# A change to a kernel

A Trainium2 kernel in Tile. Each change is traced through the code before it is run; then its result is given, and at the end why.

## The inputs

From the reference program:

~~~python
D_MODEL = 1024
BATCH = 1
SEQ = 512
DEPTH = 1
CHUNK = 64
N_PREV_CHUNKS = 8
HEAD_DIM = 64
N_HEADS_A = 8
REL_CLIP = 128
N_HEADS_B = 8
N_KV_B = 2
N_IDX_HEADS = 8
IDX_DIM = 64
TOPK_MAX = 256
Q_BLOCK = 128
ROPE_THETA = 500000.0
ROT_DIM = HEAD_DIM // 4
D_FF = 2816
EPS = 1e-6
WIDTH_A = N_HEADS_A * HEAD_DIM
WIDTH_B = N_HEADS_B * HEAD_DIM
WIDTH_KV_B = N_KV_B * HEAD_DIM
SPLIT_SIZES = (WIDTH_A, WIDTH_A, WIDTH_A,
               WIDTH_B, WIDTH_KV_B, WIDTH_KV_B,
               N_IDX_HEADS * IDX_DIM, IDX_DIM,
               N_IDX_HEADS,
               D_MODEL, D_MODEL)
D_IN = sum(SPLIT_SIZES)
N_MIXERS = 2
SB_HEADS = 16
SB_HEAD_DIM = D_MODEL // SB_HEADS
LRU_WIDTH = D_MODEL
LRU_BLOCKS = 16
LRU_BLOCK_W = LRU_WIDTH // LRU_BLOCKS
LRU_C = 8.0
CONV_W = 4
NORM_EPS = 1e-6
_drawn_inputs = setup_inputs
def setup_inputs(seed=0):
    out = dict(first_inputs(seed))
    for name, value in second_inputs(seed + 1).items():
        if name != "x":
            out[name + "_2"] = value
    return out
def setup_inputs(seed=0):
    import zlib
    import numpy as np
    out = dict(_drawn_inputs(seed))
    spreads = {}
    factors = {'n1_g': 4.362,
     'n2_g': 4.548,
     'rel_bias': 4.402,
     'n3_g': 6.512,
     'l0_ff1_norm_2': 6.249,
     'l0_mix_norm_2': 4.459,
     'l0_sb_q_norm_2': 8.0,
     'l0_sb_k_norm_2': 8.0,
     'l0_ff2_norm_2': 8.0}
    for name, (base, spread) in spreads.items():
        noise = np.random.default_rng([zlib.crc32(name.encode()), seed]).standard_normal(out[name].shape)
        drawn = base * np.exp(spread * noise) if base else spread * noise
        out[name] = __import__('jax').numpy.asarray(drawn.astype(out[name].dtype))
    for name, factor in factors.items():
        out[name] = (out[name] * factor).astype(out[name].dtype)
    return out
~~~

## The kernel

This version passes the check below.

~~~python
from contextlib import ExitStack
import numpy as np
import concourse.bass as bass
import concourse.tile as tile
from concourse import mybir
from concourse._compat import with_exitstack
F32 = mybir.dt.float32
F32R = mybir.dt.float32r
AF = mybir.ActivationFunctionType
OP = mybir.AluOpType
PSUM = bass.MemoryType.PSUM
P = 128
S = 512
D = 1024
KD = 8
DFF = 2816
NF = 22
EPS = 1e-6
NEG = -1e30
TAKEN = -3e38
T_QI, T_KI, T_QA, T_KA, T_QB, T_KB, T_GA, T_GB = 0, 4, 5, 9, 13, 17, 18, 26
N_T = 34
VCOLS = 648
VH = 324
G_N1, G_N2, G_N3, G_NF, G_F1, G_MX, G_F2 = range(7)
class Flow:
    def __init__(self):
        self.t = 0
        self.due = []
        self.dense = None
    def at(self, delay, fn):
        self.due.append((self.t + delay, fn))
    def fire(self):
        while True:
            now = [d for d in self.due if d[0] <= self.t]
            if not now:
                return
            self.due = [d for d in self.due if d[0] > self.t]
            for _, fn in now:
                fn()
    def pull(self, n):
        for _ in range(n):
            if self.dense is None or next(self.dense, 0) == 0:
                self.dense = None
                return False
            self.t += 1
            self.fire()
        return True
    def settle(self):
        while self.due:
            self.t += 1
            self.fire()
@with_exitstack
def block_kernel(ctx: ExitStack, tc: tile.TileContext, a, out):
    nc = tc.nc
    dve, act, pe, pool = nc.vector, nc.scalar, nc.tensor, nc.gpsimd
    consts = ctx.enter_context(tc.tile_pool(name="consts", bufs=1))
    wpool = ctx.enter_context(tc.tile_pool(name="wpool", bufs=3))
    slots = ctx.enter_context(tc.tile_pool(name="slots", bufs=NSLOT))
    small = ctx.enter_context(tc.tile_pool(name="small", bufs=8))
    psum = ctx.enter_context(tc.tile_pool(name="psum", bufs=8, space=PSUM))
    if MANUAL is not None:
        ctx.enter_context(tc.manual_schedule(**MANUAL))
    def sl(dt=F32):
        return slots.tile([P, S], dt, name="sl", tag="sl")
    def bank():
        return psum.tile([P, S], F32, name="ps", tag="ps")
    plan = []
    for n in range(2 * NF):
        plan.append((a["f1_in"][n], 1024))
    def out_chunks(w):
        for m in range(KD):
            for k0, nk in ((0, 8), (8, 8), (16, 6)):
                plan.append((w[m][:, k0 * P:(k0 + nk) * P], nk * P))
    def v_chunks(w, half):
        for c0, nk in ((0, 3), (3, 3), (6, 2)):
            plan.append((w[half][:, c0 * VH:(c0 + nk) * VH], nk * VH))
    def sv_chunks(half):
        for c in range(4):
            plan.append((a["sb_v"][half][:, c * 1024:(c + 1) * 1024], 1024))
    out_chunks(a["f1_out"])
    v_chunks(a["mix_v"], 0)
    for n in MIX_HEAD:
        plan.append((a["mix_t"][n], 1024))
    v_chunks(a["mix_v"], 1)
    for n in MIX_BODY:
        plan.append((a["mix_t"][n], 1024))
    for m in range(KD):
        plan.append((a["br"][m][:, :512], 512))
    for m in range(KD):
        plan.append((a["br"][m][:, 512:], 512))
    for m in range(KD):
        plan.append((a["w_out"][m], 1024))
    for n in range(2 * NF):
        plan.append((a["f2_in"][n], 1024))
    out_chunks(a["f2_out"])
    for n in range(2 * NF):
        plan.append((a["f3_in"][n], 1024))
    out_chunks(a["f3_out"])
    for kind, n in SB_ORDER:
        if kind == "v":
            sv_chunks(n)
        else:
            plan.append((a["sb_qk"][n], 1024))
            plan.append((a["sb_qk"][8 + n], 1024))
    for m in range(KD):
        plan.append((a["sb_o"][m], 1024))
    for n in range(2 * NF):
        plan.append((a["f4_in"][n], 1024))
    out_chunks(a["f4_out"])
    raws, ready, taken = [], [], [0]
    def load_ahead():
        while len(raws) < len(plan) and len(raws) < taken[0] + SPLIT_AHEAD + RAW_BUFS:
            src, n = plan[len(raws)]
            raw = wpool.tile([P, 1024], F32, name="wraw", tag="wraw", bufs=RAW_BUFS)
            nc.sync.dma_start(raw[:, :n], src)
            raws.append(raw)
    def split_ahead():
        while len(ready) < len(plan) and len(ready) < taken[0] + SPLIT_AHEAD:
            c = len(ready)
            raw, n = raws[c], plan[c][1]
            wh = wpool.tile([P, 1024], F32R, name="wh", tag="wh", bufs=SPLIT_AHEAD + 1)
            wl = wpool.tile([P, 1024], F32R, name="wl", tag="wl", bufs=SPLIT_AHEAD + 1)
            act.activation(wh[:, :n], raw[:, :n], AF.Copy)
            dve.tensor_tensor(wl[:, :n], raw[:, :n], wh[:, :n].bitcast(F32), op=OP.subtract)
            ready.append((wh, wl))
            raws[c] = None
            load_ahead()
    def weight(src, n):
        c = taken[0]
        assert str(plan[c][0]) == str(src) and plan[c][1] == n, (c, plan[c], src)
        got = ready[c]
        ready[c] = None
        taken[0] = c + 1
        load_ahead()
        return got
    def split(x):
        h = sl(F32R)
        l = sl(F32R)
        act.activation(h, x, AF.Copy)
        dve.tensor_tensor(l, x, h.bitcast(F32), op=OP.subtract)
        return h, l
    def mm3(ps, wh, wl, xh, xl, start, stop):
        pe.matmul(ps, wh, xh, start=start, stop=False)
        pe.matmul(ps, wh, xl, start=False, stop=False)
        pe.matmul(ps, wl, xh, start=False, stop=stop)
    x = [consts.tile([P, S], F32, name=f"x{k}") for k in range(KD)]
    gains = consts.tile([P, 58], F32, name="gains")
    nc.scalar.dma_start(gains, a["gains"])
    raw0 = None
    for k in range(KD):
        (nc.scalar if k % 2 else nc.sync).dma_start(x[k], a["x"][k])
        if k == 1:
            load_ahead()
    cmat = consts.tile([P, 4 * P], F32, name="cmat")
    nc.scalar.dma_start(cmat, a["cmat"])
    ones = cmat[:, 0:P]
    ident = cmat[:, P:2 * P]
    later = cmat[:, 2 * P:3 * P]
    halves = cmat[:, 3 * P:4 * P]
    act.preload_act_table_set("natural_log_exp_and_others")
    def gain(n, k):
        return gains[:, n * 8 + k:n * 8 + k + 1]
    epst = consts.tile([P, 1], F32, name="epst")
    dve.memset(epst, EPS)
    def rsqrt(out_t, ps, scale):
        y = sl()
        act.activation(y, ps, AF.Ln, scale=scale, bias=epst)
        act.activation(y, y, AF.Exp, scale=-0.5)
        t = sl()
        dve.scalar_tensor_tensor(t, y, -0.5 * scale, y, op0=OP.mult, op1=OP.mult)
        dve.scalar_tensor_tensor(t, ps, EPS / scale, t, op0=OP.add, op1=OP.mult)
        dve.scalar_tensor_tensor(out_t, t, 1.5, y, op0=OP.add, op1=OP.mult)
    class Norm:
        def __init__(self):
            self.acc = None
        def add(self, t, scale=1.0):
            if self.acc is None:
                self.acc = sl()
                act.activation(self.acc, t, AF.Square, scale=scale)
            else:
                sq = sl()
                act.activation(sq, t, AF.Square, scale=scale)
                dve.tensor_tensor(self.acc, self.acc, sq, op=OP.add)
        def total(self):
            ps = bank()
            pe.matmul(ps, ones, self.acc, start=True, stop=True)
            return ps
        def rstd(self):
            ps = self.total()
            act.preload_act_table_set("natural_log_exp_and_others")
            r = sl()
            rsqrt(r, ps, 1.0 / D)
            return r
    def scaled_split(t, g):
        h = sl(F32R)
        l = sl(F32R)
        act.activation(h, t, AF.Copy, scale=g)
        dve.scalar_tensor_tensor(l, t, g, h.bitcast(F32), op0=OP.mult, op1=OP.subtract)
        return h, l
    def proj(ps, src, n, xs, k0=0, total=KD):
        wh, wl = weight(src, n)
        nk = n // P
        for k in range(nk):
            c = slice(k * P, (k + 1) * P)
            mm3(ps, wh[:, c], wl[:, c], xs[k0 + k][0], xs[k0 + k][1], k0 + k == 0, k0 + k == total - 1)
            if k == nk - 1:
                split_ahead()
            yield 1
    def run(g):
        for _ in g:
            pass
    def ffn(xs, rstd, w_in, w_out, done, lag=2):
        hid = []
        rs = None
        wait = []
        def finish(pg, pu):
            g = sl()
            dve.tensor_tensor(g, pg, rs, op=OP.mult)
            act.activation(g, g, AF.Silu)
            dve.tensor_tensor(g, pu, g, op=OP.mult)
            hid.append(split(g))
        for f in range(NF):
            pg, pu = bank(), bank()
            run(proj(pg, w_in[2 * f], 1024, xs))
            run(proj(pu, w_in[2 * f + 1], 1024, xs))
            wait.append((pg, pu))
            if f == 0:
                rs = rstd()
            if f + 1 >= lag:
                for w in wait:
                    finish(*w)
                wait = []
        for m in range(KD):
            ps = bank()
            for k0, nk in ((0, 8), (8, 8), (16, 6)):
                run(proj(ps, w_out[m][:, k0 * P:(k0 + nk) * P], nk * P, hid, k0, NF))
            t = sl()
            dve.scalar_tensor_tensor(t, ps, 0.5, rs, op0=OP.mult, op1=OP.mult)
            dve.tensor_tensor(x[m], x[m], t, op=OP.add)
            done(m)
    norm = Norm()
    xs = []
    for k in range(KD):
        xs.append(scaled_split(x[k], gain(G_N1, k)))
        if k < 2:
            split_ahead()
    def rstd1():
        for k in range(KD):
            norm.add(x[k])
        return norm.rstd()
    later_r = consts.tile([P, P], F32R, name="later_r")
    dve.tensor_copy(later_r, later)
    ones_r = consts.tile([P, P], F32R, name="ones_r")
    dve.tensor_copy(ones_r, ones)
    cc = consts.tile([P, KD], F32, name="cc")
    dve.tensor_tensor(cc, gains[:, G_NF * 8:G_NF * 8 + 8], gains[:, G_F1 * 8:G_F1 * 8 + 8], op=OP.mult)
    qg = consts.tile([P, 1], F32, name="qg")
    dve.tensor_scalar(qg, gains[:, 56:57], 0.125, None, op0=OP.mult)
    adm = consts.tile([P, P], F32, name="adm")
    pool.memset(adm, 0.0)
    pool.memset(adm[0:64, 64:128], NEG)
    nrm2 = Norm()
    hs = []
    def done1(m):
        nrm2.add(x[m])
        hs.append(scaled_split(x[m], gain(G_N2, m)))
    ffn(xs, rstd1, a["f1_in"], a["f1_out"], done1, lag=3)
    F = Flow()
    cs = [sl(), sl()]
    nc.scalar.dma_start(cs[0], a["rope"][0])
    nc.scalar.dma_start(cs[1], a["rope"][1])
    turned = [sl(), sl()]
    for t in turned:
        pool.memset(t, 0.0)
    def column_of(r, out_c):
        pt = bank()
        for b in range(4):
            pe.transpose(pt[:, b * P:(b + 1) * P], r[:, b * P:(b + 1) * P], ident)
        for b in range(4):
            dve.tensor_copy(out_c[:, b:b + 1], pt[:, b * P:b * P + 1])
    rcol = consts.tile([P, 4], F32, name="rcol")
    state = {}
    T = {}
    def evac(ps, scale=1.0):
        t = sl()
        if scale == 1.0:
            dve.tensor_tensor(t, ps, state["r"], op=OP.mult)
        else:
            dve.scalar_tensor_tensor(t, ps, scale, state["r"], op0=OP.mult, op1=OP.mult)
        return t
    def rope(t, n):
        r = turned[0]
        turned.reverse()
        for b in (0, 64):
            nc.scalar.dma_start(r[b:b + 8, :], t[b + 8:b + 16, :])
            nc.scalar.dma_start(r[b + 8:b + 16, :], t[b:b + 8, :])
        def finish():
            u = sl()
            dve.tensor_tensor(u, r, cs[1], op=OP.mult)
            dve.tensor_tensor(t, t, cs[0], op=OP.mult)
            dve.tensor_tensor(t, t, u, op=OP.add)
            T[n] = t
        F.at(5, finish)
    def t_tile(n):
        ps = bank()
        yield from proj(ps, a["mix_t"][n], 1024, hs)
        def finish():
            scale = 0.125 if n < T_KI or T_QA <= n < T_KA or T_QB <= n < T_KB else 1.0
            t = evac(ps, scale)
            if n <= T_KI or T_QB <= n <= T_KB:
                F.at(2, lambda: rope(t, n))
            else:
                T[n] = t
        F.at(1, finish)
    vab = [sl() for _ in range(4)]
    vb = consts.tile([P, 4, 136], F32, name="vb")
    wsc = consts.tile([P, 4, 8], F32, name="wsc")
    def v_tile(half):
        pv = [bank() for _ in range(4)]
        for c0, nk in ((0, 3), (3, 3), (6, 2)):
            wh, wl = weight(a["mix_v"][half][:, c0 * VH:(c0 + nk) * VH], nk * VH)
            for b in range(4):
                for k in range(nk):
                    kk = c0 + k
                    hh, hl = hs[kk][0][:, b * P:(b + 1) * P], hs[kk][1][:, b * P:(b + 1) * P]
                    c = slice(k * VH, (k + 1) * VH)
                    pe.matmul(pv[b][:, :VH], hh, wh[:, c], start=kk == 0, stop=False)
                    pe.matmul(pv[b][:, :VH], hh, wl[:, c], start=False, stop=False)
                    pe.matmul(pv[b][:, :VH], hl, wh[:, c], start=False, stop=kk == KD - 1)
                if b == 3:
                    split_ahead()
                yield 1
        def finish():
            for b in range(4):
                r = rcol[:, b:b + 1]
                if half == 0:
                    dve.tensor_scalar(vb[:, b, :], pv[b][:, :136], r, None, op0=OP.mult)
                    dve.tensor_scalar(vab[b][:, :VH - 136], pv[b][:, 136:VH], r, None, op0=OP.mult)
                else:
                    dve.tensor_scalar(vab[b][:, VH - 136:], pv[b][:, :VH], r, None, op0=OP.mult)
            if half == 0:
                dve.tensor_scalar(wsc, vb[:, :, 128:136], 8.0 ** -0.5, None, op0=OP.mult)
        if half == 0:
            state["r"] = nrm2.rstd()
            F.at(6, lambda: column_of(state["r"], rcol))
            F.at(7, finish)
        else:
            F.at(1, finish)
    def head_dense():
        yield from v_tile(0)
        for n in MIX_HEAD:
            yield from t_tile(n)
    ga = {}
    oa, ob = [None] * 4, [None] * 4
    def body_dense():
        yield from v_tile(1)
        for n in MIX_BODY:
            yield from t_tile(n)
        for m in range(KD):
            ps = bank()
            yield from proj(ps, a["br"][m][:, :512], 512, oa, 0, 4)
            def finish(ps=ps, m=m):
                t = sl()
                act.copy(t, ps)
                ga[m] = t
            F.at(1, finish)
    bmask = [adm, None, None, None]
    def scores():
        rl = {}
        items = [(i, h) for i in (3, 2, 1) for h in range(8)]
        def add(i, h, t):
            n = (i + 1) * P
            dve.scalar_tensor_tensor(bmask[i][:, :n], t[:, :n], wsc[:, i, h:h + 1], bmask[i][:, :n],
                                     op0=OP.mult, op1=OP.add)
        prev = None
        for i, h in items:
            n = (i + 1) * P
            if h == 0:
                bmask[i] = sl()
                pool.memset(bmask[i][:, :n], 0.0)
                pool.memset(bmask[i][0:64, n - 64:n], NEG)
            hr = slice((h % 2) * 64, (h % 2) * 64 + 64)
            ps = bank()
            pe.matmul(ps[:, :n], T[T_QI + h // 2][hr, i * P:(i + 1) * P], T[T_KI][hr, :n], start=True, stop=True)
            t = sl()
            act.activation(t[:, :n], ps[:, :n], AF.Relu)
            if prev is not None:
                add(*prev)
            prev = (i, h, t)
            yield 1
        add(*prev)
        yield 1
    def topk():
        for i in (3, 2, 1):
            n = (i + 1) * P
            sc = bmask[i]
            for _ in range(16):
                m8 = small.tile([P, 8], F32, name="m8")
                dve.max(m8, sc[:, :n])
                yield 1
                dve.match_replace(sc[:, :n], m8, sc[:, :n], TAKEN)
                yield 1
            dve.tensor_scalar(sc[:, :n], sc[:, :n], 0.5 * TAKEN, NEG, op0=OP.is_gt, op1=OP.mult)
            yield 1
    def attention(heads, per_step):
        items = [(h, i) for h in range(len(heads)) for i in range(4)]
        live = {}
        pts = {}
        def front(h, i):
            q, kt, hr, v_of, add_of, emit = heads[h]
            n = (i + 1) * P
            ps = bank()
            pe.matmul(ps[:, :n], q()[hr, i * P:(i + 1) * P], kt()[hr, :n], start=True, stop=True)
            s = sl()
            mx = small.tile([P, 1], F32, name="mx")
            sm = small.tile([P, 1], F32, name="sm")
            dve.tensor_tensor_reduce(s[:, :n], ps[:, :n], add_of(i), -1.0, 3e38, OP.add, OP.min, mx)
            act.activation(s[:, :n], s[:, :n], AF.Exp, bias=mx, scale=-1.0, accum_out=sm)
            live[h, i] = (s, sm)
        def norm_(h, i):
            s, sm = live[h, i]
            n = (i + 1) * P
            dve.reciprocal(sm, sm)
            act.activation(s[:, :n], s[:, :n], AF.Copy, scale=sm)
        def turn(h, i):
            s, _ = live.pop((h, i))
            pt = bank()
            for j in range(i + 1):
                pe.transpose(pt[:, j * P:(j + 1) * P], s[:, j * P:(j + 1) * P], ident)
            if i == 0:
                pts[h] = slots.tile([P, S], F32, name="sl", tag="sl"), sl(), sl(), sl()
            for j in range(i + 1):
                act.copy(pts[h][j][:, i * P:(i + 1) * P], pt[:, j * P:(j + 1) * P])
        def back(h):
            q, kt, hr, v_of, add_of, emit = heads[h]
            po = bank()
            pt = pts.pop(h)
            for j in range(4):
                pe.matmul(po[:, j * P:], v_of(j), pt[j][:, j * P:], start=j == 0, stop=j == 3)
            emit(po, hr)
        for t in range(len(items) + 3):
            if t < len(items):
                front(*items[t])
            if 2 <= t < len(items) + 2:
                turn(*items[t - 2])
            if t >= 3 and items[t - 3][1] == 3:
                back(items[t - 3][0])
            for _ in range(per_step):
                next(tk, 0)
            yield 1
            if t < len(items):
                norm_(*items[t])
    def emitter(store, n):
        box = {}
        def emit(po, hr):
            if "o" not in box:
                box["o"] = sl()
                act.copy(box["o"][hr, :], po[hr, :])
            else:
                act.copy(box["o"][hr, :], po[hr, :])
                store[n] = split(box["o"])
        return emit
    bias = {}
    def bias_of(h):
        bias[h] = sl()
        nc.gpsimd.dma_start(bias[h], a["bias"][h])
        pool.memset(bias[h][0:64, S - 64:S], NEG)
    heads_a, heads_b = [], []
    for n in range(4):
        ea, eb = emitter(oa, n), emitter(ob, n)
        for g in range(2):
            h = 2 * n + g
            hr = slice(g * 64, g * 64 + 64)
            def add_a(i, h=h):
                if i == 0 and h + 2 < 8:
                    bias_of(h + 2)
                return bias[h][:, S - (i + 1) * P:]
            heads_a.append((lambda n=n: T[T_QA + n], lambda n=n: T[T_KA + n], hr,
                            lambda j, n=n: vab[j][:, n * P:(n + 1) * P], add_a, ea))
            heads_b.append((lambda n=n: T[T_QB + n], lambda: T[T_KB], hr, lambda j: vb[:, j, 0:128],
                            lambda i: bmask[i][:, :(i + 1) * P], eb))
    F.dense = head_dense()
    while F.pull(1):
        pass
    F.dense = body_dense()
    F.pull(3)
    bias_of(0)
    bias_of(1)
    credit = 0.0
    def weave(side, rate):
        nonlocal credit
        for _ in side:
            credit += rate
            k = int(credit)
            credit -= k
            F.pull(k)
    weave(scores(), RATE_SC)
    while T_KA not in T:
        F.pull(1)
    F.pull(2)
    tk = topk()
    weave(attention(heads_a + heads_b, 3), RATE_AB)
    while F.pull(1):
        pass
    F.settle()
    mg = []
    def gates(m):
        if m < KD:
            for t in (T[T_GB + m], T[T_GA + m]):
                act.activation(t, t, AF.Sigmoid)
    gates(0)
    gates(1)
    for m in range(KD):
        pb = bank()
        run(proj(pb, a["br"][m][:, 512:], 512, ob, 0, 4))
        gates(m + 2)
        sa, sb = T.pop(T_GA + m), T.pop(T_GB + m)
        pool.tensor_tensor(sa, ga[m], sa, op=OP.mult)
        dve.tensor_tensor(sb, pb, sb, op=OP.mult)
        dve.tensor_tensor(sa, sa, sb, op=OP.add)
        mg.append(split(sa))
    norm = Norm()
    xs = []
    for m in range(KD):
        ps = bank()
        run(proj(ps, a["w_out"][m], 1024, mg))
        dve.tensor_tensor(x[m], ps, x[m], op=OP.add)
        norm.add(x[m])
        xs.append(scaled_split(x[m], gain(G_N3, m)))
    nf, nf1 = Norm(), Norm()
    ys = []
    def done2(m):
        nf.add(x[m])
        nf1.add(x[m], gain(G_NF, m))
        ys.append(scaled_split(x[m], cc[:, m:m + 1]))
    ffn(xs, norm.rstd, a["f2_in"], a["f2_out"], done2)
    def rstd_pair():
        r = nf.rstd()
        ps = nf1.total()
        m1 = sl()
        dve.tensor_tensor(m1, ps, r, op=OP.mult)
        dve.tensor_tensor(m1, m1, r, op=OP.mult)
        r2 = sl()
        rsqrt(r2, m1, 1.0 / D)
        dve.tensor_tensor(r2, r2, r, op=OP.mult)
        state["nf"] = r
        return r2
    nx = Norm()
    zs = []
    def done3(m):
        nx.add(x[m])
        zs.append(scaled_split(x[m], gain(G_MX, m)))
    def ffn3_norm():
        r2 = rstd_pair()
        for m in range(KD):
            dve.scalar_tensor_tensor(x[m], x[m], gain(G_NF, m), state["nf"], op0=OP.mult, op1=OP.mult)
        return r2
    ffn(ys, ffn3_norm, a["f3_in"], a["f3_out"], done3)
    F = Flow()
    v = [[None, None] for _ in range(4)]
    rcol2 = consts.tile([P, 4], F32, name="rcol2")
    Q, K = {}, {}
    def sv_tile(half):
        pv = [bank() for _ in range(4)]
        for c in range(4):
            wh, wl = weight(a["sb_v"][half][:, c * 1024:(c + 1) * 1024], 1024)
            for b in range(4):
                for k in range(2):
                    kk = c * 2 + k
                    hh, hl = zs[kk][0][:, b * P:(b + 1) * P], zs[kk][1][:, b * P:(b + 1) * P]
                    cl = slice(k * S, (k + 1) * S)
                    pe.matmul(pv[b], hh, wh[:, cl], start=kk == 0, stop=False)
                    pe.matmul(pv[b], hh, wl[:, cl], start=False, stop=False)
                    pe.matmul(pv[b], hl, wh[:, cl], start=False, stop=kk == KD - 1)
                    if b == 3 and k == 1:
                        split_ahead()
                    yield 1
        def finish():
            for b in range(4):
                v[b][half] = sl()
                dve.tensor_scalar(v[b][half], pv[b], rcol2[:, b:b + 1], None, op0=OP.mult)
        F.at(1, finish)
    def qk_tile(n, which, g):
        ps = bank()
        yield from proj(ps, a["sb_qk"][n], 1024, zs)
        if "r2" not in state:
            state["r2"] = nx.rstd()
            F.at(7, lambda: column_of(state["r2"], rcol2))
        def first():
            t = sl()
            dve.tensor_tensor(t, ps, state["r2"], op=OP.mult)
            sq = sl()
            act.activation(sq, t, AF.Square)
            F.at(3, lambda: second(t, sq))
        def second(t, sq):
            pm = bank()
            pe.matmul(pm, halves, sq, start=True, stop=True)
            rs = sl()
            rsqrt(rs, pm, 1.0 / 64)
            dve.scalar_tensor_tensor(t, t, g, rs, op0=OP.mult, op1=OP.mult)
            which[n % 8] = t
        F.at(1, first)
    def sb_dense():
        for kind, n in SB_ORDER:
            if kind == "v":
                yield from sv_tile(n)
            else:
                yield from qk_tile(n, Q, qg)
                yield from qk_tile(8 + n, K, gains[:, 57:58])
    COLS = {0: (0, 0), 1: (1, 0), 3: (1, 384), 2: (2, 0)}
    os_ = [None] * KD
    def stick():
        live = {}
        o = {}
        def front(h):
            q, k = Q[h // 2], K[h // 2]
            hr = slice((h % 2) * 64, (h % 2) * 64 + 64)
            pz = [bank() for _ in range(3)]
            for sb in (0, 1, 3, 2):
                b, c = COLS[sb]
                w = S - sb * P
                pe.matmul(pz[b][:, c:c + w], k[hr, sb * P:(sb + 1) * P], q[hr, sb * P:], start=True, stop=True)
            return pz
        def soft(pz):
            lb, sh, slo = [], [], []
            ls = []
            for b in range(3):
                w = 256 if b == 2 else S
                l = sl()
                act.activation(l[:, :w], pz[b][:, :w], AF.Abs)
                act.activation(l[:, :w], l[:, :w], AF.Exp, scale=-1.0)
                act.activation(l[:, :w], l[:, :w], AF.Ln, bias=1.0)
                t = sl()
                dve.scalar_tensor_tensor(t[:, :w], pz[b][:, :w], 0.0, l[:, :w], op0=OP.min, op1=OP.subtract)
                lb.append(t)
                dve.scalar_tensor_tensor(l[:, :w], pz[b][:, :w], 0.0, l[:, :w], op0=OP.max, op1=OP.add)
                for sb in range(4):
                    if COLS[sb][0] == b:
                        d = l[:, COLS[sb][1]:COLS[sb][1] + P]
                        pool.affine_select(d, d, pattern=[[1, P]], compare_op=OP.is_gt, fill=0.0,
                                           base=0, channel_multiplier=-1)
                ls.append(l)
            for b in range(3):
                w = (S, 384, 256)[b]
                hh, ll = sl(F32R), sl(F32R)
                act.activation(hh[:, :w], ls[b][:, :w], AF.Copy)
                dve.tensor_tensor(ll[:, :w], ls[b][:, :w], hh[:, :w].bitcast(F32), op=OP.subtract)
                sh.append(hh)
                slo.append(ll)
            return lb, ls, sh, slo
        def middle(sp, sh, slo):
            pc = [bank() for _ in range(3)]
            for sb in (0, 1, 3, 2):
                b, c = COLS[sb]
                for j in range(sb, 4):
                    bj, cj = COLS[j]
                    w = S - j * P
                    dst = pc[b][:, c + (j - sb) * P:c + (j - sb) * P + w]
                    if w == P:
                        pe.matmul(dst, later if j == sb else ones, sp[bj][:, cj:cj + w], start=j == sb, stop=True)
                        continue
                    m = later_r if j == sb else ones_r
                    for part in (sh, slo):
                        pe.matmul(dst, m, part[bj][:, cj:cj + w], start=j == sb and part is sh, stop=False)
            return pc
        def weights(lb, pc):
            for b in range(3):
                w = 256 if b == 2 else S
                dve.tensor_tensor(lb[b][:, :w], lb[b][:, :w], pc[b][:, :w], op=OP.subtract)
                act.activation(lb[b][:, :w], lb[b][:, :w], AF.Exp)
                for sb in range(4):
                    if COLS[sb][0] == b:
                        d = lb[b][:, COLS[sb][1]:COLS[sb][1] + P]
                        pool.affine_select(d, d, pattern=[[1, P]], compare_op=OP.is_gt, fill=0.0,
                                           base=0, channel_multiplier=-1)
        def back(h, lb):
            n = h // 2
            hr = slice((h % 2) * 64, (h % 2) * 64 + 64)
            po = bank()
            for sb in range(4):
                b, c = COLS[sb]
                w = S - sb * P
                pe.matmul(po[:, sb * P:], v[sb][n // 4][:, (n % 4) * P:(n % 4 + 1) * P], lb[b][:, c:c + w],
                          start=sb == 0, stop=sb == 3)
            if h % 2 == 0:
                o[n] = sl()
            act.copy(o[n][hr, :], po[hr, :])
            if h % 2:
                os_[n] = split(o.pop(n))
        H = 16
        for t in range(H + 2):
            if t < H:
                while min(t // 2 + 1, 7) not in K and F.pull(1):
                    pass
                while t // 2 not in K:
                    F.t += 1
                    F.fire()
                pz = front(t)
                live[t] = soft(pz)
            yield 1
            if 1 <= t <= H:
                lb, ls, sh, slo = live[t - 1]
                pc = middle(ls, sh, slo)
                weights(lb, pc)
                live[t - 1] = lb
            yield 1
            if t >= 2:
                while v[0][(t - 2) // 8] is None and F.pull(1):
                    pass
                back(t - 2, live.pop(t - 2))
            yield 1
    F.dense = sb_dense()
    while 0 not in K:
        F.pull(1)
    credit = 0.0
    weave(stick(), RATE_SB)
    while F.pull(1):
        pass
    F.settle()
    norm = Norm()
    xs = []
    for m in range(KD):
        ps = bank()
        run(proj(ps, a["sb_o"][m], 1024, os_))
        dve.tensor_tensor(x[m], ps, x[m], op=OP.add)
        norm.add(x[m])
        xs.append(scaled_split(x[m], gain(G_F2, m)))
    def done4(m):
        nc.sync.dma_start(out[m], x[m])
    ffn(xs, norm.rstd, a["f4_in"], a["f4_out"], done4)
NSLOT = 70
RAW_BUFS = 4
SPLIT_AHEAD = 2
MANUAL = dict(engines={mybir.EngineType.PE, mybir.EngineType.Activation, mybir.EngineType.SP})
RATE_SC = 1.4
RATE_AB = 3.6
RATE_SB = 2.7
MIX_HEAD = [T_KI, 0, 1, 2, 3]
MIX_BODY = [T_QA, T_KA, T_QA + 1, T_KA + 1, T_QA + 2, T_KA + 2, T_QA + 3, T_KA + 3, T_QB, T_QB + 1, T_QB + 2,
            T_QB + 3, T_KB] + list(range(T_GA, T_GA + 16))
SB_ORDER = [("q", 0), ("v", 0), ("q", 1), ("q", 2), ("q", 3), ("q", 4), ("q", 5), ("v", 1), ("q", 6), ("q", 7)]
def _tiles(w, order=None):
    kk, n = w.shape
    t = w.reshape(kk // P, P, n // P, P).transpose(2, 1, 0, 3).reshape(n // P, P, kk)
    return np.ascontiguousarray(t if order is None else t[order])
def _cols(w, half):
    n = w.shape[1]
    return np.ascontiguousarray(w.reshape(KD, P, n // half, half).transpose(2, 1, 0, 3).reshape(n // half, P, KD * half))
def _rope_consts():
    inv = np.power(np.float32(500000.0), -np.arange(0, 16, 2, dtype=np.float32) / np.float32(16))
    ang = np.arange(S, dtype=np.float32)[None, :] * inv.astype(np.float32)[:, None]
    c = np.ones((P, S), np.float32)
    s = np.zeros((P, S), np.float32)
    for b in (0, 64):
        c[b:b + 16] = np.concatenate([np.cos(ang)] * 2)
        s[b:b + 16] = np.concatenate([-np.sin(ang), np.sin(ang)])
    return np.stack([c, s]).astype(np.float32)
def _const_mats():
    i = np.arange(P)
    ones = np.ones((P, P), np.float32)
    ident = np.eye(P, dtype=np.float32)
    later = (i[:, None] > i[None, :]).astype(np.float32)
    halves = (i[:, None] // 64 == i[None, :] // 64).astype(np.float32)
    return np.concatenate([ones, ident, later, halves], axis=1)
def _layout(inp):
    g = lambda n: np.asarray(inp[n])
    r = {}
    r["x"] = np.ascontiguousarray(g("x")[0].T.reshape(KD, P, S))
    cols = [g("n1_g")[0], g("n2_g")[0], g("n3_g")[0], g("nf_g"), g("l0_ff1_norm_2"), g("l0_mix_norm_2"),
            g("l0_ff2_norm_2")]
    cols = [c.reshape(KD, P).T for c in cols]
    cols += [np.concatenate([g(n)] * 2)[:, None] for n in ("l0_sb_q_norm_2", "l0_sb_k_norm_2")]
    r["gains"] = np.ascontiguousarray(np.concatenate(cols, axis=1))
    r["cmat"] = _const_mats()
    r["rope"] = _rope_consts()
    pair = np.stack([np.arange(NF), NF + np.arange(NF)], axis=1).ravel()
    for n, wi, wo in (("f1", g("ffn1_w_in")[0], g("ffn1_w_out")[0]), ("f2", g("ffn2_w_in")[0], g("ffn2_w_out")[0]),
                      ("f3", g("l0_ff1_w_in_2"), g("l0_ff1_w_out_2")), ("f4", g("l0_ff2_w_in_2"), g("l0_ff2_w_out_2"))):
        r[n + "_in"] = _tiles(wi, pair)
        r[n + "_out"] = _tiles(wo)
    w = g("w_in")[0]
    ofs = np.cumsum([0, 512, 512, 512, 512, 128, 128, 512, 64, 8, 1024, 1024])
    qa, ka, va, qb, kb, vb, qi, ki, wi, ga, gb = (np.arange(ofs[i], ofs[i + 1]) for i in range(11))
    perm = np.concatenate([np.concatenate([np.arange(h * 64, h * 64 + 64), np.arange((h + 4) * 64, (h + 5) * 64)])
                           for h in range(4)])
    r["mix_t"] = _tiles(w[:, np.concatenate([qi, ki, ki, qa, ka, qb[perm], kb, ga, gb])])
    r["mix_v"] = _cols(w[:, np.concatenate([vb, wi, va])], VH)
    q = np.arange(P)[:, None]
    c = np.arange(S)[None, :]
    r["bias"] = np.ascontiguousarray(g("rel_bias")[0][:, np.clip(384 + q - c, -128, 128) + 128])
    br = [_tiles(g("w_branch_a")[0]), _tiles(g("w_branch_b")[0][perm])]
    r["br"] = np.ascontiguousarray(np.concatenate(br, axis=2))
    r["w_out"] = _tiles(g("w_out")[0])
    wq = g("l0_sb_w_qkv_2")
    r["sb_qk"] = _tiles(wq[:, :2048])
    r["sb_v"] = _cols(wq[:, 2048:], S)
    r["sb_o"] = _tiles(g("l0_sb_w_o_2"))
    return r
def kernel(**inputs):
    import concourse.bacc as bacc
    from concourse.bass_utils import run_bass_kernel_spmd as run
    arrays = _layout(inputs)
    nc = bacc.Bacc("TRN2", target_bir_lowering=False, num_devices=1)
    aps = {n: nc.dram_tensor(f"in_{n}_dram", v.shape, mybir.dt.from_np(v.dtype), kind="ExternalInput").ap()
           for n, v in arrays.items()}
    out = nc.dram_tensor("out_0_dram", (KD, P, S), F32, kind="ExternalOutput").ap()
    with tile.TileContext(nc) as tc:
        block_kernel(tc, aps, out)
    r = run(nc, [{f"in_{n}_dram": v for n, v in arrays.items()}], core_ids=[0])
    o = r.results[0]["out_0_dram"].reshape(D, S)
    return np.ascontiguousarray(o.T).reshape(1, S, D)
~~~

## The check

Each version is built for the chip and then run in the instruction-level simulator with its race detector on. The run must end, and the outputs must be finite and agree with the reference within bounds. A version can fail by a data race, a semaphore race, a deadlock, NaN or inf, wrong values, a read of memory that it has not written, or a refusal by the build. The simulator fills memory that was never written with NaN and refuses most reads of bytes that still belong to an earlier tile. Tile gives a tile its slot at its first write; tiles of one tag take their slots in the order in which the code first writes them, while other ready work may be reordered; a deadlock over slots is found when the kernel is built.

## Change 1, to the kernel above

~~~diff
--- before.py
+++ after.py
@@ -40,11 +40,13 @@
                 fn()
     def pull(self, n):
         for _ in range(n):
-            if self.dense is None or next(self.dense, 0) == 0:
-                self.dense = None
-                return False
+            got = 0 if self.dense is None else next(self.dense, 0)
             self.t += 1
             self.fire()
+            if got == 0:
+                self.dense = None
+            if got != 1:
+                return False
         return True
     def settle(self):
         while self.due:
@@ -109,14 +111,14 @@
         plan.append((a["f4_in"][n], 1024))
     out_chunks(a["f4_out"])
     raws, ready, taken = [], [], [0]
-    def load_ahead():
-        while len(raws) < len(plan) and len(raws) < taken[0] + SPLIT_AHEAD + RAW_BUFS:
+    def load_ahead(most=SPLIT_AHEAD + RAW_BUFS):
+        while len(raws) < len(plan) and len(raws) < taken[0] + most:
             src, n = plan[len(raws)]
             raw = wpool.tile([P, 1024], F32, name="wraw", tag="wraw", bufs=RAW_BUFS)
             nc.sync.dma_start(raw[:, :n], src)
             raws.append(raw)
-    def split_ahead():
-        while len(ready) < len(plan) and len(ready) < taken[0] + SPLIT_AHEAD:
+    def split_ahead(most=SPLIT_AHEAD):
+        while len(ready) < len(plan) and len(ready) < taken[0] + most:
             c = len(ready)
             raw, n = raws[c], plan[c][1]
             wh = wpool.tile([P, 1024], F32R, name="wh", tag="wh", bufs=SPLIT_AHEAD + 1)
@@ -147,11 +149,10 @@
     x = [consts.tile([P, S], F32, name=f"x{k}") for k in range(KD)]
     gains = consts.tile([P, 58], F32, name="gains")
     nc.scalar.dma_start(gains, a["gains"])
-    raw0 = None
+    load_ahead(1)
     for k in range(KD):
-        (nc.scalar if k % 2 else nc.sync).dma_start(x[k], a["x"][k])
-        if k == 1:
-            load_ahead()
+        nc.sync.dma_start(x[k], a["x"][k])
+    load_ahead()
     cmat = consts.tile([P, 4 * P], F32, name="cmat")
     nc.scalar.dma_start(cmat, a["cmat"])
     ones = cmat[:, 0:P]
@@ -241,14 +242,12 @@
             done(m)
     norm = Norm()
     xs = []
+    split_ahead(1)
     for k in range(KD):
         xs.append(scaled_split(x[k], gain(G_N1, k)))
-        if k < 2:
-            split_ahead()
-    def rstd1():
-        for k in range(KD):
-            norm.add(x[k])
-        return norm.rstd()
+    split_ahead()
+    for k in range(KD):
+        norm.add(x[k])
     later_r = consts.tile([P, P], F32R, name="later_r")
     dve.tensor_copy(later_r, later)
     ones_r = consts.tile([P, P], F32R, name="ones_r")
@@ -265,7 +264,7 @@
     def done1(m):
         nrm2.add(x[m])
         hs.append(scaled_split(x[m], gain(G_N2, m)))
-    ffn(xs, rstd1, a["f1_in"], a["f1_out"], done1, lag=3)
+    ffn(xs, norm.rstd, a["f1_in"], a["f1_out"], done1)
     F = Flow()
     cs = [sl(), sl()]
     nc.scalar.dma_start(cs[0], a["rope"][0])
@@ -608,6 +607,18 @@
             else:
                 yield from qk_tile(n, Q, qg)
                 yield from qk_tile(8 + n, K, gains[:, 57:58])
+        for m in range(EARLY):
+            early.append((bank(), weight(a["sb_o"][m], 1024)))
+            if m == 0:
+                split_ahead()
+            for k in range(7):
+                while os_[k] is None:
+                    yield 2
+                ps, (wh, wl) = early[m]
+                c = slice(k * P, (k + 1) * P)
+                mm3(ps, wh[:, c], wl[:, c], *os_[k], k == 0, False)
+                yield 1
+    early = []
     COLS = {0: (0, 0), 1: (1, 0), 3: (1, 384), 2: (2, 0)}
     os_ = [None] * KD
     def stick():
@@ -721,8 +732,14 @@
     norm = Norm()
     xs = []
     for m in range(KD):
-        ps = bank()
-        run(proj(ps, a["sb_o"][m], 1024, os_))
+        if m < EARLY:
+            ps, (wh, wl) = early[m]
+            c = slice(7 * P, 8 * P)
+            mm3(ps, wh[:, c], wl[:, c], *os_[7], False, True)
+            split_ahead()
+        else:
+            ps = bank()
+            run(proj(ps, a["sb_o"][m], 1024, os_))
         dve.tensor_tensor(x[m], ps, x[m], op=OP.add)
         norm.add(x[m])
         xs.append(scaled_split(x[m], gain(G_F2, m)))
@@ -736,6 +753,7 @@
 RATE_SC = 1.4
 RATE_AB = 3.6
 RATE_SB = 2.7
+EARLY = 3
 MIX_HEAD = [T_KI, 0, 1, 2, 3]
 MIX_BODY = [T_QA, T_KA, T_QA + 1, T_KA + 1, T_QA + 2, T_KA + 2, T_QA + 3, T_KA + 3, T_QB, T_QB + 1, T_QB + 2,
             T_QB + 3, T_KB] + list(range(T_GA, T_GA + 16))
~~~

### Trace

1. Hunks in order.
- `pull`: ticks `t` and fires even on exhaustion, keeps the generator alive on a yielded 2, returns False for any value but 1.
- `load_ahead(most)`, `split_ahead(most)`: limits become parameters; tags wraw, wh, wl.
- Start: one raw load, then all eight `x[k]` on sync, then the other raws.
- First ffn: `split_ahead(1)`, `xs`, `split_ahead()`, squares emitted up front; lag 3 becomes 2.
- `sb_dense`: up to three `sb_o` tiles accumulate k=0..6 early; three PSUM banks and three weight pairs are held.
- Final `sb_o` loop: k=7 is finished for m<3. `EARLY = 3` is new.

2. Defaults and names. `most=SPLIT_AHEAD + RAW_BUFS` is evaluated when `block_kernel` runs, after the module constants exist. `early` and `os_` are assigned below `sb_dense` but before `F.dense = sb_dense()`, so the closures resolve. `c`, `wh` and `wl` become locals of the outer function; every inner function using those names assigns its own. `raw0` had no reader.

3. Start-up order. SP issues raw0, x0..x7, raw1..raw3, then raw4 and raw5. With 4 wraw slots raw4 waits for the split of raw0, and raw5 for that of raw1. Can this circle? ACT's split 0 needs only raw0, first on SP. The `xs` copies need `gains` and `x`, all ahead of raw4. Split 1 needs raw1, also ahead of raw4. No circle. `weight` then finds `ready` of length 2 with `taken` 0, and plan entry 0 is `f1_in[0]`.

4. First ffn. `norm.rstd` at f=0 reads `acc`, written by eight `norm.add` calls. Banks: four for two pairs plus one for the total, under 8, and `finish` runs only after `rs` is set. Slots: 16 for `xs` plus a few temporaries at the start. At the end of the f loop 44 `hid` plus 16 `xs` plus `rs` is 61, leaving 9 for `g` and temporaries.

5. `pull` in the first Flow. Exhaustion now costs one extra tick. Does a delayed function fire too late or out of place? It fires one tick earlier relative to the consumers. Tile 3 of the head ends at X; its rope starts at X+3 and finishes at X+8. `F.pull(1)` at exhaustion reaches X+1, `F.pull(3)` X+4, and scores take T[3] only at h=6 after about 8 more ticks. The two `turned` buffers still alternate. A pull with `dense` None ticks once and returns False, so `while F.pull(1)` ends.

6. When does the early part start? The dense body is 16 tiles of 8 plus two v tiles of 32, 192 ticks. `front` at t=12 forces K[7], so the body is consumed by then. `back(11)` comes at t=13, so at t=12 the stored entries are `os_[0]`..`os_[4]`, the last stored at t=11. While K[7] is pending, the four ticks of `F.at(1)` and `F.at(3)` come from early steps or from yielded 2s. If a 2 breaks the pull loop, `while t // 2 not in K` advances the clock itself. v[0][1] precedes K[6] in `SB_ORDER`, so t=10 finds it.

7. Can the dense generator be dropped or stay unfinished? A 2 leaves `self.dense` set. `os_[5]` appears at t=13, `os_[6]` at t=15, both inside the weave. After the weave `while F.pull(1)` meets no 2, because every `os_` entry is filled, so all 21 early steps are emitted and `early` has three members before the final loop. `os_[7]` is stored at t=17, also before it.

8. PSUM. The accumulating banks stay open: do three of them starve `front` and `middle`? Up to `back(13)` only m=0 is open, since it needs `os_[6]`. That leaves 7 banks for 3 `pz`, 3 `pc` and 1 `po`. m=1 and m=2 open after `back(13)`, when no `front` remains; 3 open plus 3 `pc` plus 1 `po` is 7. Any pz(15) bank still held is released by `soft(15)`, already emitted. Would `soft` itself wait on slots freed only by `middle`? At t=12 the sl count is about 4 for Q and K, 8 for v, 1 for r2, 10 for os, 27 for lb, ls, sh and slo, and 1 for o: 51, plus a handful of K[7] temporaries, below 70. `soft` therefore proceeds.

9. Accumulation bits. `k == 0` gives `start` only to the first matmul in each early bank, and the closing `mm3(..., False, True)` adds. The Trainium skill's PSUM page says a start clears the bits of its own bank only; each open tile owns a whole bank, so starts elsewhere leave it alone. The bank's first reader is the DVE add after the closing mm3.

10. Weight slots, 3 per tag. Let c0 be the plan index of `sb_o[0]`. After K[7], taken=c0 and ready=c0+2. Early m=0 takes c0; `split_ahead` makes c0+2 in the slot of the K[7] weight, whose matmuls are finished. m=1 takes c0+1, m=2 takes c0+2: `ready` is exactly c0+3 long, so no index error, and the plan order matches the assert.

11. Final loop, m=0. taken=c0+3, ready=c0+3, so `split_ahead` makes two pairs: c0+3 in the slot of c0, and c0+4 in the slot of c0+1, whose last reader is the mm3 of m=1, emitted later. Does ACT, in program order, then block that mm3? PE's next instruction is that mm3; it needs `os_[7]`, the early bank and pair c0+1, all emitted before the stalled copy. PE advances, the slot frees, ACT continues. DVE's `wl` waits behind `wh`. Calls at m=1 and m=2 split nothing; m=3 takes c0+3 and splits c0+5 into the slot of c0+2, finished at m=2. No cycle.

12. Raw loads. With taken=c0+3, loads run to c0+8. Raw c0+7 waits for split c0+3, and SP stalls there. Split c0+3 reads raw c0+3, loaded earlier into the slot of c0-1, and `done4`'s SP stores come long after. Raw c0+8 waits for split c0+4, which step 11 frees. Operands in the new mm3 calls are F32R SBUF tiles, as PE takes from `proj`.

13. Weighing. No fault was found. The riskiest new access is the write of pair c0+4 into the slot still needed by early tile 1; it is closed by `mm3(ps, wh[:, c], wl[:, c], *os_[7], False, True)`, which depends on nothing behind the stalled ACT copy. The forecast is a pass, with a slot deadlock as the leftover risk.

Verdict before the run: it passes the check (chance of passing: 88 in 100).

### Result

The version passed the check.

## Why change 1 passed

A near version deadlocked:

~~~text
DeadlockException: Deadlock detected!
Tile wraw_13113 (needed by I-13114, InstDMACopy from kernel.py::118) is waiting for a slot of tag 'wraw' (without tag= or offset=, a tile's tag is its name) of pool 'wpool' (bufs=4); all of that tag's slots are held by wraw_12443, wraw_12489, wraw_12608, wraw_12734.
Tile wh_13115 (needed by I-13117, InstActivation from kernel.py::126) is waiting for a slot of tag 'wh' (without tag= or offset=, a tile's tag is its name) of pool 'wpool' (bufs=3); all of that tag's slots are held by wh_12603, wh_12729, wh_12736.
If the tiles on a line above must be live at the same time, raise bufs= for their tag or give some of them another tag.
[cut]
~~~

From that version to this one:

~~~diff
--- before.py
+++ after.py
@@ -610,5 +610,6 @@
         for m in range(EARLY):
             early.append((bank(), weight(a["sb_o"][m], 1024)))
-            split_ahead()
+            if m == 0:
+                split_ahead()
             for k in range(7):
                 while os_[k] is None:
@@ -753,5 +754,5 @@
 RATE_AB = 3.6
 RATE_SB = 2.7
-EARLY = 2
+EARLY = 3
 MIX_HEAD = [T_KI, 0, 1, 2, 3]
 MIX_BODY = [T_QA, T_KA, T_QA + 1, T_KA + 1, T_QA + 2, T_KA + 2, T_QA + 3, T_KA + 3, T_QB, T_QB + 1, T_QB + 2,
~~~

The place most easily broken is the three-slot `wh`/`wl` rotation. Each early `sb_o` pair stays held until `mm3(ps, wh[:, c], wl[:, c], *os_[7], False, True)`, and `os_[7]` needs ACT work from the end of `stick()`. ACT is in `MANUAL`, so a copy waiting for a slot stops what follows it.

Let c0 be the first `sb_o` pair. `if m == 0:` lets only c0+2 be split early, into the slot of c0-1, which has no later reader. c0, c0+1 and c0+2 then fill the tag.

The near version called `split_ahead()` at m=1 too. That copy of c0+3 needs the slot of c0, whose last reader needs `os_[7]`, whose ACT copies come behind it. The message fits: `wh_13115` waits while `wh_12603`, `wh_12729` and `wh_12736`, likely c0 to c0+2, hold the tag. `wraw_13113` follows, likely raw c0+7 behind the unsplit c0+3.

In the final loop the split of c0+4 waits for c0+1, but that reader needs nothing behind it. The deciding rule is in the code: `bufs=SPLIT_AHEAD + 1` is 3.

On a chip. No chip run of this version is shown, and a pass in the simulator leaves that open.

The trace in hindsight. Steps 10 and 11 decided it: c0+2 reuses the slot of c0-1, and the mm3 of m=1 depends on nothing behind the stalled copy of c0+4. Recounted, both hold, as do the load limit c0+8 in step 12, the 192 ticks in step 6 and the 21 early steps in step 7.

Step 8 is false in "8 for v": at t=12 only four v tiles still have readers, since `v[sb][n // 4]` reads half 0 only for heads 0 to 7 and `back(7)` ran at t=9. Its total 51 becomes 47, still under 70, so its conclusion stands.

The pass settles step 13's leftover doubt, a slot deadlock. Step 11 names the hazard but not the missing early splits at m=1 and m=2.

To carry over. When weight tiles are held across a phase in a small rotating tag, check for each prefetch copy whose slot it takes, and whether that tile's last reader needs work queued behind the copy on the same in-order engine.
